# Hybrid gMLP and sparse attention step for prompt and paged decode tokens

A Trainium2 kernel in Tile, and a series of changes to it. Each change is traced through the code, then its result is given.

The kernel normalises and projects 1,024 prompt tokens and 64 sample tokens, computes compressed, window and selected attention beside the gMLP branch, and multiplies the joined result by `w_out`. Matrix products accumulate in PSUM and are evacuated by VectorE and ScalarE into SBUF tiles, while DMAs issued on `nc.sync` move inputs, outputs and scratch tensors such as `q_scr` and `b_scr`. Tiles come from pools in which all tiles of one tag share that tag's slots, and semaphores are generated from the recorded reads and writes. For the sample sequences, `page_table` is broadcast to all partitions and combined with the host constant `c_gather`, held in `onb`, to form `pg` and the gather indices. In the later stages the attention and output pieces are written under `tc.manual_schedule` for TensorE, ScalarE and VectorE.

## The inputs

The reference program's inputs, by name, type and shape:

~~~text
x_prompt: float32 [1, 1024, 1024]
x_sample: float32 [8, 8, 1024]
cache_kv: float32 [1, 640, 128, 4, 2, 64]
state_win: float32 [1, 8, 512, 2, 2, 64]
page_table: int32 [8, 64]
norm_g: float32 [1, 1024]
w_in: float32 [1, 1024, 3352]
ln_g: float32 [1, 512]
ln_b: float32 [1, 512]
w_s: float32 [1, 8, 128, 128]
b_s: float32 [1, 8, 128]
cmp_pos: float32 [1, 2, 32, 64]
w_cmp1: float32 [1, 2, 2048, 128]
b_cmp1: float32 [1, 2, 128]
w_cmp2: float32 [1, 2, 128, 64]
w_out: float32 [1, 1024, 1024]
final_g: float32 [1024]
~~~

## The kernel

This version passes the check below. Parts that the changes do not touch are left out, as marked.

~~~python
from contextlib import ExitStack
import numpy as np
import concourse.bass as bass
import concourse.tile as tile
from concourse import mybir
from concourse.masks import make_identity
from concourse._compat import with_exitstack
F32 = mybir.dt.float32
F32R = mybir.dt.float32r
BF16 = mybir.dt.bfloat16
I32 = mybir.dt.int32
AF = mybir.ActivationFunctionType
ALU = mybir.AluOpType
AX = mybir.AxisListType
PSUM = bass.MemoryType.PSUM
DRAM = bass.MemoryType.DRAM
P = 128
SEQ = 1024
NS = 64
NB = 8
TD = 8
T = NS + SEQ
NT = 9
DM = 1024
KC = DM // P
DA = 512
HD = 64
PAST = 8192
EPS = 1e-6
NEG = -1e30
SCALE = 0.125
C_U, C_V, C_ZA, C_Q, C_KV, C_G, C_ZB = 0, 512, 1024, 1536, 2048, 2816, 2840
D_IN = 3352
TGRP = [(0, 364), (364, 362), (726, 362)]
def tok_cols(t):
    return (0, NS) if t == 0 else (NS + P * (t - 1), P)
class Clock:
    LAG = 0.1
    def __init__(self):
        self.t = {"PE": 0.0, "ACT": 0.0, "DVE": 0.0, "POOL": 0.0, "DMA": 0.0}
        self.busy = 0.0
        self.written, self.used, self.home, self.turn = {}, {}, {}, {}
    @staticmethod
    def name(ap):
        return ap.tensor.name
    def place(self, ap, pool, tag, bufs):
        k = self.turn.get((pool, tag), 0)
        self.turn[pool, tag] = k + 1
        home = self.home[self.name(ap)] = (pool, tag, k % bufs)
        self.used.setdefault(home, 0.0)
    def free(self, pool, tag, bufs, ahead=0):
        return self.used.get((pool, tag, (self.turn.get((pool, tag), 0) + ahead) % bufs), 0.0)
    def ready(self, ap):
        return self.written.get(self.name(ap), 0.0)
    def issue(self, eng, took, outs, ins, after=0.0):
        names = [self.name(x) for x in ins]
        start = max([self.t[eng]] + [self.written.get(n, 0.0) for n in names]
                    + [self.used.get(self.home.get(self.name(x)), 0.0) for x in outs if eng != "PE" or
                       self.written.get(self.name(x), 0.0) == 0.0])
        end = self.t[eng] = start + took
        if eng == "PE":
            self.busy += took
        for n in names + [self.name(x) for x in outs]:
            if n in self.home:
                self.used[self.home[n]] = max(self.used[self.home[n]], end + self.LAG)
        for x in outs:
            self.written[self.name(x)] = end + after + self.LAG
class Timed:
    def __init__(self, engine, name, clock):
        self.engine, self.label, self.clock = engine, name, clock
    def __getattr__(self, op):
        fn = getattr(self.engine, op)
        if self.label == "SP" and op != "dma_start" or not callable(fn):
            return fn
        def call(*args, **kw):
            aps = [x for x in list(args) + list(kw.values()) if isinstance(x, bass.AP)]
            out = kw["out"] if "out" in kw else aps[0] if aps else None
            if out is not None:
                outs = [out] + ([kw["accum_out"]] if isinstance(kw.get("accum_out"), bass.AP) else [])
                ins = [x for x in aps if not any(x is y for y in outs)]
                self.clock.issue(*self.cost(op, out, ins, args, kw, outs))
            return fn(*args, **kw)
        return call
    def cost(self, op, out, ins, args, kw, outs):
        size = lambda x: int(np.prod([int(v) for v in x.shape[1:]]))
        n = max([size(x) for x in [out] + ins])
        if self.label == "SP":
            return "DMA", int(np.prod([int(v) for v in out.shape])) * 4 / 250e3, outs, ins, 2.5
        if self.label == "PE":
            n = size(out)
            if op == "transpose":
                return "PE", 0.86e-3 * n, outs, ins
            dt = args[1].dtype
            width = min(1.0, size(args[1]) / P)
            if dt == F32:
                return "PE", max(1.7e-3 * n * width, 0.064), outs, ins
            return "PE", max(0.46e-3 * n * width, 0.032), outs, ins
        if self.label == "DVE":
            return "DVE", 0.15 + n / 960.0, outs, ins
        if self.label == "ACT":
            return "ACT", 0.19 + n / 1400.0 + (0.2 if len(outs) > 1 else 0.0), outs, ins
        return "POOL", 0.2 + n / 400.0, outs, ins
class Pool:
    def __init__(self, pool, name, bufs, clock):
        self.pool, self.label, self.bufs, self.clock, self.count = pool, name, bufs, clock, {}
    def tile(self, shape, dtype, name, tag=None, bufs=None):
        kw = {k: v for k, v in (("tag", tag), ("bufs", bufs)) if v is not None}
        ap = self.pool.tile(shape, dtype, name=name, **kw)
        self.count[tag or name] = bufs or self.bufs
        self.clock.place(ap, self.label, tag or name, bufs or self.bufs)
        return ap
    def free(self, tag, ahead=0):
        return self.clock.free(self.label, tag, self.count.get(tag, self.bufs), ahead)
@with_exitstack
def tile_hymba_gmlp_nsa_decode_step(
# ... lines 116 to 118 left out
    w_s, b_s, cmp_pos, w_cmp1, b_cmp1, w_cmp2, w_out, final_g,
    c_cos, c_sin, c_cosT, c_sinT, c_tril, c_blk, c_caus, c_cmask, c_sumg, c_exp, c_new, c_win, c_gather,
    y_prompt, y_sample, new_kv_p, new_win_p, new_kv_s, new_win_s, new_v_s,
):
    nc = tc.nc
    clock = Clock()
    V, A, G, TE, SY = (Timed(e, n, clock) for e, n in ((nc.vector, "DVE"), (nc.scalar, "ACT"), (nc.gpsimd, "POOL"),
                                                       (nc.tensor, "PE"), (nc.sync, "SP")))
    def pool(es, name, bufs=1, space=None, side=None):
        kw = {} if space is None else {"space": space}
        if side is not None:
            kw["side"] = side
        if space is not DRAM:
            kw["reuse_waits"] = "tile"
        return Pool(es.enter_context(tc.tile_pool(name=name, bufs=bufs, **kw)), name, bufs, clock)
    kvp = new_kv_p.rearrange("l b t c h d -> (l b t) (c h d)")
# ... lines 135 to 138 left out
    q_scr = dram.tile([2, P, 4, T], F32, name="q_scr")
    b_scr = dram.tile([P, 4, T], F32, name="b_scr")
    kcv_scr = dram.tile([SEQ, 256], F32, name="kcv_scr")
    k_scr = dram.tile([SEQ, 256], F32, name="k_scr")
    a_scr = dram.tile([P, 4, T], F32, name="a_scr")
    g_scr = dram.tile([NS, 24], F32, name="g_scr")
    cp = pool(ctx, "cp")
    ident = cp.tile([P, P], F32, name="ident")
    make_identity(nc, ident)
    identb = cp.tile([P, P], BF16, name="identb")
    V.tensor_copy(identb, ident)
    pers = pool(ctx, "pers")
    vn = pers.tile([P, NT, 256], F32, name="vn")
    gates = pers.tile([P, NT, 24], F32, name="gates")
    V.memset(gates[:, 0, :], 0.0)
    qsT = pers.tile([P, 2, 4, NS], F32, name="qsT")
    idx = pers.tile([P, 4, P], I32, name="idx")
    pgt = pers.tile([NB, 64], I32, name="pgt")
    idx3 = pers.tile([P, 64, 3], I32, name="idx3")
    gs = pers.tile([P, 4, 3], F32, name="gs")
    ks_nat = pers.tile([NS, 256], F32, name="ks_nat")
    with ExitStack() as es:
# ... lines 161 to 168 left out
        xh0 = pxT.tile([P, KC, NS + T], F32R, name="xh")
        xh = xh0[:, :, NS:]
        xl = pxT.tile([P, KC, T], F32R, name="xl")
        def rstd_of(ms):
            a, b, c = (ptmp.tile([P, NT], F32, name=f"rs{i}", tag=f"rs{i}", bufs=4)[:, :ms.shape[1]] for i in range(3))
# ... lines 174 to 183 left out
        def load_w(c0, n, perm=None):
            wh, wl, splits = load_raw(c0, n, perm)
            for split in splits:
                split()
            return wh, wl
        def load_raw(c0, n, perm=None, low=(V, V)):
# ... lines 190 to 192 left out
            wh = pw.tile([P, KC, 280], F32R, name="wh", tag="wh")
            wl = pw.tile([P, KC, 280], F32R, name="wl", tag="wl")
            for half in range(2):
                raw = praw.tile([P, 4, 280], F32, name="wraw", tag="wraw")
# ... lines 197 to 203 left out
                def split(copy=A.copy, half=half, raw=raw):
                    ks = slice(half * 4, half * 4 + 4)
                    copy(wh[:, ks, :n], raw[:, :, :n])
                    low[half].tensor_tensor(wl[:, ks, :n], raw[:, :, :n], wh[:, ks, :n].bitcast(F32), op=ALU.subtract)
                splits.append(split)
            return wh, wl, splits
        def proj_tok(w, n, evac, tiles=(1, 2, 3, 4, 5, 6, 7, 8, 0)):
            wh, wl = w
            for t in tiles:
                c0, m = tok_cols(t)
                acc = psA.tile([P, 512], F32, name="acc", tag="acc")
                if t == 0:
                    for k in range(KC):
                        for ww in (wh, wl):
                            TE.matmul(acc[:, :n], xh0[:, k, 0:P], ww[:, k, :n], start=(k == 0 and ww is wh),
                                      stop=(k == KC - 1 and ww is wl))
                    both_ = ptmp.tile([NS, 280], F32, name="hilo", tag="hilo", bufs=1)
                    A.copy(both_[:, :n], acc[NS:, :n])
                    V.tensor_tensor(both_[:, :n], both_[:, :n], acc[:NS, :n], op=ALU.add)
                    evac(t, m, both_)
                    continue
                for i in range(3 * KC):
                    k, c = (i % KC, i // KC) if t == 1 else (i // 3, i % 3)
                    xx, ww = ((xh, wh), (xl, wh), (xh, wl))[c]
                    TE.matmul(acc[:, :n], xx[:, k, c0:c0 + P], ww[:, k, :n], start=(i == 0), stop=(i == 3 * KC - 1))
                evac(t, m, acc)
        with ExitStack() as es2:
            px = pool(es2, "px", 2)
            gB = px.tile([P, DM], F32, name="gB", bufs=1)
            table = ptmp.tile([P, 1], F32, name="table", bufs=1)
# ... lines 234 to 236 left out
            ss = px.tile([P, NT], F32, name="ss", bufs=1)
            V.memset(ss, 1.0)
            ss2 = px.tile([P, 1], F32, name="ss2", bufs=1)
            X = {}
            def load_x(t):
                n = tok_cols(t)[1]
                xt = px.tile([P, DM], F32, name="xt", tag="xt", bufs=4)
# ... lines 244 to 248 left out
            def square(t):
                n, (xt, cuts) = tok_cols(t)[1], X[t]
                sq = px.tile([P, DM], BF16, name="sq", tag="sq", bufs=1)
# ... lines 252 to 254 left out
            def root_a(t):
                rs = [ptmp.tile([P, NT], F32, name=f"rs{i}", tag=f"rs{i}", bufs=4)[:, :1] for i in range(3)]
# ... lines 257 to 260 left out
            def root_b(t):
                rs = X[t][2]
                A.activation(rs[2], rs[1], AF.Sqrt)
            def norm(t):
                n, (xt, cuts, rs) = tok_cols(t)[1], X[t]
                r = newton(*rs)
                xn = px.tile([P, DM], F32, name="xn", tag="xn", bufs=3)
# ... lines 268 to 270 left out
            def x_T(t):
                (c0, n), xn = tok_cols(t), X.pop(t)
                for k4 in range(2):
                    pt = psT.tile([P, 4, P], F32, name="pt", tag="pt")
# ... lines 275 to 283 left out
            def ev_kcv(t, m, acc):
                s = ptmp.tile([P, 256], F32, name="kcv", tag="kcv")
# ... lines 286 to 335 left out
            with tc.high_priority(-3000):
                onb = px.tile([P, 9], F32, name="onb", bufs=1)
                SY.dma_start(onb[:, 8:9], c_gather[:, 8:9])
                for q in range(4):
                    for m in range(4):
                        r0 = 32 * q + 8 * m
                        SY.dma_start(onb[r0:r0 + 8, 0:8],
                                     c_gather[32 * q:32 * q + 32, 0:8].rearrange("(n m) k -> m n k", m=4)[m])
                ptb = px.tile([P, P, 4], I32, name="ptb", tag="sq", bufs=1)
                SY.dma_start(ptb.rearrange("p a b -> p (a b)"),
                             page_table.rearrange("(o b) n -> o (b n)", o=1).to_broadcast([P, NB * 64]))
                ptf = px.tile([P, P, 4], F32, name="ptf", bufs=1)
                V.tensor_copy(ptf, ptb)
                pg = px.tile([P, P], F32, name="pg", bufs=1)
                V.tensor_scalar(pg, ptf[:, :, 0], onb[:, 0:1], None, op0=ALU.mult)
                for i in range(1, 4):
                    V.scalar_tensor_tensor(pg, ptf[:, :, i], onb[:, i:i + 1], pg, op0=ALU.mult, op1=ALU.add)
                for m, c in ((0, 3), (1, 6), (2, 7)):
                    V.tensor_scalar(idx3[:, :, m].rearrange("p (a e) -> p a e", e=16),
# ... lines 355 to 359 left out
        aT = pk1.tile([P, 4, T], F32, name="aT")
        cosB = late.tile([P, NT, 64], F32, name="cosB")
        sinB = late.tile([P, NT, 64], F32, name="sinB")
# ... lines 363 to 366 left out
        lngB = late.tile([P, 512], F32, name="lngB")
        lnbB = late.tile([P, 512], F32, name="lnbB")
        SY.dma_start(lngB, ln_g[0:1, :].to_broadcast([P, 512]))
        SY.dma_start(lnbB, ln_b[0:1, :].to_broadcast([P, 512]))
        tril = late.tile([P, P], F32, name="tril")
        SY.dma_start(tril, c_tril)
        blk = late.tile([NS, NS], F32, name="blk")
        SY.dma_start(blk, c_blk)
        bsB = late.tile([P, 4, P], F32, name="bsB")
# ... lines 376 to 378 left out
        v_sb = pool(es3, "pv").tile([P, NT, 512], F32, name="v_sb")
        def proj_col(w, nblk, evac):
            wh, wl = w
            for cb in range(nblk):
                for t0, n in TGRP:
                    acc = psA.tile([P, 512], F32, name="acc", tag="acc")
# ... lines 385 to 391 left out
        def ev_v(half):
            def f(t, m, acc):
                A.activation(v_sb[:m, t, half * 256:half * 256 + 256], acc[:m, :256], AF.Gelu_apprx_tanh)
            return f
        def ln_mix(t):
# ... lines 397 to 403 left out
            pm = psT.tile([P, 4, P], F32, name="pm", tag="pt")
# ... lines 405 to 415 left out
        def rope(dst, src, t, n, nh):
# ... lines 417 to 419 left out
            r1 = ptmp.tile([P, 4, 64], F32, name="r1", tag="r1")[:n, :nh]
            r2 = ptmp.tile([P, 4, 64], F32, name="r2", tag="r2")[:n, :nh]
# ... lines 422 to 425 left out
        def ev_kv(br):
            def f(t, m, acc):
                s = ptmp.tile([P, 128], F32, name="kraw", tag="kraw")
                o = ptmp.tile([P, 256], F32, name="krot", tag="krot")
                A.copy(s[:m], acc[:m, 0:128])
                A.copy(vn[:m, t, br * 128:br * 128 + 128], acc[:m, 128:256])
                kd = ks_nat[:, br * 128:br * 128 + 128] if t == 0 else o[:m, 0:128]
                rope(kd.rearrange("p (h d) -> p h d", d=64), s[:m].rearrange("p (h d) -> p h d", d=64), t, m, 2)
                V_ = vn[:m, t, br * 128:br * 128 + 128]
                if t == 0:
                    if br == 0:
                        SY.dma_start(kvs[:, 256:384], kd)
                        SY.dma_start(kvs[:, 384:512], V_)
                    else:
                        for b in range(NB):
                            SY.dma_start(wins[b, 504:512, 0:128], ks_nat[b * TD:(b + 1) * TD, 128:256])
                            SY.dma_start(wins[b, 504:512, 128:256], vn[b * TD:(b + 1) * TD, 0, 128:256])
                else:
                    r0 = (t - 1) * P
                    SY.dma_start(k_scr[r0:r0 + P, br * 128:br * 128 + 128], kd)
                    if br == 0:
                        SY.dma_start(kvp[r0:r0 + P, 256:384], kd)
                        SY.dma_start(kvp[r0:r0 + P, 384:512], V_)
                    elif r0 >= 512:
                        SY.dma_start(winp[r0 - 512:r0 - 512 + P, 0:128], kd)
                        SY.dma_start(winp[r0 - 512:r0 - 512 + P, 128:256], V_)
                if br == 1:
                    A.copy(gates[:m, t, :], acc[:m, 256:280])
# ... lines 454 to 456 left out
        wsT = late.tile([P, 8, P], F32, name="wsT")
        wsn = ptmp.tile([P, 8, P], F32, name="wsn", tag="wsn", bufs=1)
        SY.dma_start(wsn, w_s[0].rearrange("g t s -> t g s"))
        for g4 in range(2):
            pt = psT.tile([P, 4, P], F32, name="pt", tag="pt")
# ... lines 462 to 464 left out
        rep = late.tile([TD, NS], F32, name="rep")
        V.tensor_copy(rep.rearrange("s (b j) -> s b j", j=TD), ident[:TD, None, :TD].to_broadcast([TD, NB, TD]))
        pr = psT.tile([P, 512], F32, name="pr", tag="pt")
        w88 = late.tile([TD, 8, TD], F32, name="w88")
        V.tensor_copy(w88, wsT[:TD, :, :TD])
        TE.matmul(pr[:NS, :64], rep, w88.rearrange("s g t -> s (g t)"), start=True, stop=True)
        wbd = late.tile([NS, 8, NS], F32, name="wbd")
# ... lines 472 to 481 left out
        mv = late.tile([P, NT, 2], F32, name="mv")
        G.memset(mv, 1.0)
        ln_r = {}
        for g_ in ((1, 2, 3, 4, 5, 6, 7, 8), (0,)):
            for t in g_:
                n = tok_cols(t)[1]
                st = ptmp.tile([P, 6], F32, name="st", tag="st")
# ... lines 489 to 504 left out
        def ev_u(i, fn):
            def f(cb, t0, n, acc):
                s = puz.tile([P, 364], F32, name="uz", tag="uz", bufs=3)
                A.activation(s[:, :n], acc[:, :n], fn)
                a = aT[:, 2 * i + cb, t0:t0 + n]
                G.tensor_tensor(a, a, s[:, :n], op=ALU.mult)
            return f
# ... lines 512 to 516 left out
        cosT = pqT.tile([P, T], F32, name="cosT", bufs=1)
        sinT = pqT.tile([P, T], F32, name="sinT", bufs=1)
        SY.dma_start(cosT, c_cosT)
        SY.dma_start(sinT, c_sinT)
        def ev_q(i):
            def f(cb, t0, n, acc):
                g = 2 * i + cb
                q = pqT.tile([P, 364], F32, name="qT", tag="qT")[:, :n]
                sw = pqT.tile([P, 364], F32, name="qsw", tag="qsw")[:, :n]
                r = pqT.tile([P, 364], F32, name="qrT", tag="qrT")[:, :n]
                A.mul(q, acc[:, :n], SCALE)
                for k in range(4):
                    k2 = k ^ 1
                    A.mul(sw[32 * k:32 * k + 32], acc[32 * k2:32 * k2 + 32, :n], SCALE)
                G.tensor_tensor(r, q, cosT[:, t0:t0 + n], op=ALU.mult)
                G.tensor_tensor(sw, sw, sinT[:, t0:t0 + n], op=ALU.mult)
                G.tensor_tensor(r, r, sw, op=ALU.add)
                for j, x in ((0, q), (1, r)):
                    SY.dma_start(q_scr[j, :, g, t0:t0 + n], x)
                    if t0 == 0:
                        V.tensor_copy(qsT[:, j, g, :], x[:, 0:NS])
# ... lines 538 to 547 left out
        def ev_zb(i):
            def f(cb, t0, n, acc):
                s = puz.tile([P, 364], F32, name="uz", tag="uz", bufs=3)
                A.activation(s[:, :n], acc[:, :n], AF.Silu)
                SY.dma_start(b_scr[:, 2 * i + cb, t0:t0 + n], s[:, :n])
            return f
# ... lines 554 to 557 left out
    ocmp = pers2.tile([P, 4, 64], F32, name="ocmp")
    qb = pers2.tile([P, 2, NB, 64], F32, name="qb")
# ... lines 560 to 564 left out
    knT = pers2.tile([P, 2, NS], F32, name="knT")
    part_w = pers2.tile([P, 4, 2, 64], F32, name="part_w")
    st_w = pers2.tile([P, 4, 3, 2], F32, name="st_w")
    zlast = pers2.tile([P, 4, P], F32, name="zlast")
    def keys_T(kv_t, kt):
        pk = psP.tile([P, 4, P], F32, name="pk3", tag="p")
        for i in range(4):
            TE.transpose(pk[:, i, :], kv_t[:, i, 0:P], ident)
        A.copy(kt, pk.rearrange("p a t -> p (a t)"))
        return kt
    def probs_T(Pt, n, pT, copy=None):
        m = Pt.shape[1] // n
        pp_ = psP.tile([P, 4, P], F32, name="pp3", tag="p")
        for i in range(m):
            TE.transpose(pp_[:n, i, :], Pt[:, i * n:i * n + n], ident)
        (copy or V.tensor_copy)(pT[:n, :m], pp_[:n, :m])
        return [pT[:n, i, :] for i in range(m)]
    def weighted(o, pTs, vals, first, last):
        for i, pT in enumerate(pTs):
            for r in range(4):
                TE.matmul(o[r * 32:r * 32 + 32, :], pT[:, r * 32:r * 32 + 32],
                          vals[r // 2][i][:, (r % 2) * 64:(r % 2) * 64 + 64],
                          start=(first and i == 0), stop=(last and i == len(pTs) - 1), tile_position=(0, r * 32))
    with ExitStack() as es:
# ... lines 589 to 597 left out
        causb = c2.tile([P, 2, P], BF16, name="causb")
        cmask = c2.tile([P, 8, 64], F32, name="cmask")
        def load_masks():
            causf = pt2.tile([P, 2, P], F32, name="causf", tag="pc", bufs=1)
            SY.dma_start(causf, c_caus.rearrange("i q k -> q i k"))
            V.tensor_copy(causb, causf)
            SY.dma_start(cmask, c_cmask.rearrange("(t q) m -> q t m", q=P))
        imp = c2.tile([P, 512], F32, name="imp")
        sumg = c2.tile([P, 32], F32, name="sumg")
        expm = c2.tile([P, P], F32, name="expm")
# ... lines 608 to 610 left out
        pet = c2a.tile([P, 32], F32, name="pet")
        SY.dma_start(pet, cmp_pos[0].rearrange("k s (b d) -> (k s b) d", d=32))
        b1 = c2a.tile([P, 2], F32, name="b1")
        SY.dma_start(b1, b_cmp1[0].rearrange("k x -> x k"))
        pp = psP.tile([P, 512], F32, name="pp", tag="p")
        TE.transpose(pp[:32, :P], pet, ident)
        pe = c2a.tile([P, 4, 8], F32, name="pe")
        for q in range(4):
            V.tensor_copy(pe[32 * q:32 * q + 32], pp[:32, :P].rearrange("p (kr q c) -> p kr q c", q=4, c=8)[:, :, q, :])
        w2 = c2a.tile([P, 2, 64], F32, name="w2")
        SY.dma_start(w2, w_cmp2[0].rearrange("k x d -> x k d"))
        pU = c2a.tile([P, 2, 4, 4, 67], F32, name="pU", tag="kT")
# ... lines 623 to 628 left out
        for j2 in range(2):
            R = c2r.tile([P, 2, 2, 256], F32, name="Rp", tag="w1raw")
# ... lines 631 to 639 left out
        w1 = c2w.tile([P, 4, 8, P], F32, name="w1")
        pacc = psP.tile([P, 2, 2, 66], F32, name="pacc", tag="p")
# ... lines 642 to 651 left out
        bias1 = c2a.tile([P, 2], F32, name="bias1")
        V.tensor_tensor(bias1, pacc[:, :, 0, 65], b1, op=ALU.add)
        Gp = c2r.tile([P, 2, 2, 64], F32, name="Gp", tag="w1raw")
        for k in range(2):
            A.activation(Gp[:, k], pacc[:, k, :, 0:64], AF.Gelu_apprx_tanh, bias=bias1[:, k:k + 1])
        kcP = c2a.tile([P, P], F32, name="kcP")
        vcP = c2a.tile([P, P], F32, name="vcP")
        V.memset(kcP, 0.0)
        V.memset(vcP, 0.0)
        pm = psP.tile([P, 512], F32, name="pm", tag="p")
# ... lines 662 to 667 left out
        kT = c2a.tile([P, 4, SEQ], F32R, name="kT", tag="kT")
        for kt in range(8):
            if kt % 2 == 0:
                kd = c2r.tile([P, 8, 2, 64], F32, name="kd", tag="w1raw")
# ... lines 672 to 675 left out
            pk = psP.tile([P, 4, P], F32, name="pk2", tag="p")
# ... lines 677 to 682 left out
        newm = pat.tile([P, 4, NS], F32, name="newm", bufs=1)
        wmask = c2.tile([P, TD], F32, name="wmask")
        def sample_loads():
            SY.dma_start(sumg, c_sumg)
            SY.dma_start(expm, c_exp)
            SY.dma_start(newm, c_new.rearrange("r (p k) -> r p k", p=4))
            SY.dma_start(wmask, c_win)
        def sample_setup():
            pk0 = psP.tile([P, 4, P], F32, name="pk0", tag="p")
# ... lines 692 to 699 left out
        def window(p_):
            st = st_w[:, p_]
            kvw = pt2.tile([P, 2, 4, 256], F32, name="kvw", tag="G", bufs=1)
            kvt, kts = [kvw[:, b2] for b2 in range(2)], []
            for b2 in range(2):
                b = 2 * p_ + b2
                src = state_win[0, b].rearrange("t c h d -> t (c h d)")
                SY.dma_start(kvt[b2], src.rearrange("(i p) e -> p i e", p=P))
                SY.dma_start(wins[b, 0:120, :], kvt[b2][8:, 0, :])
                SY.dma_start(wins[b, 120:504, :].rearrange("(i p) e -> p i e", p=P), kvt[b2][:, 1:4, :])
            yield 0.0
            yield 0.0
            yield 0.0
            for b2 in range(2):
                kts.append(keys_T(kvt[b2], pat.tile([P, 512], F32, name="ktw", tag="WT", bufs=2)))
                yield 0.5
            pn = psP.tile([P, 512], F32, name="psn", tag="p")
            for br in range(2):
                for b2 in range(2):
                    TE.matmul(pn[b2 * 64:b2 * 64 + 64, br * NS:br * NS + NS], qb[:, 1, 2 * p_ + b2, :], knT[:, br, :],
                              start=True, stop=True)
            ps = psP.tile([P, 512], F32, name="psw", tag="p")
            for b2 in range(2):
                TE.matmul(ps[b2 * 64:b2 * 64 + 64, :], qb[:, 1, 2 * p_ + b2, :], kts[b2], start=True, stop=True)
            Sw = pat.tile([P, 512], F32, name="Sw", bufs=1)
            Sn = pat.tile([P, P], F32, name="Sn", bufs=1)
            V.tensor_tensor(Sn[:, 0:NS], pn[:, 0:NS], newm[:, p_, :], op=ALU.add)
            V.tensor_tensor(Sn[:, NS:P], pn[:, NS:P], newm[:, p_, :], op=ALU.add)
            V.reduce_max(st[:, 0], Sn.rearrange("p (a k) -> p a k", k=NS), axis=AX.X)
            V.tensor_tensor(Sw[:, 0:TD], ps[:, 0:TD], wmask, op=ALU.add)
            A.copy(Sw[:, TD:512], ps[:, TD:512])
            yield 1.2
            V.reduce_max(st[:, 1, 1:2], Sw, axis=AX.X)
            V.tensor_tensor(st[:, 0, 1:2], st[:, 0, 1:2], st[:, 1, 1:2], op=ALU.max)
            V.tensor_scalar(st[:, 2], st[:, 0], -1.0, None, op0=ALU.mult)
            s2 = pt2.tile([P, 1], F32, name="s2", tag="s2")
            A.activation(Sw, Sw, AF.Exp, bias=st[:, 2, 1:2], accum_out=s2)
            for k in range(2):
                A.activation(Sn[:, k * NS:k * NS + NS], Sn[:, k * NS:k * NS + NS], AF.Exp, bias=st[:, 2, k:k + 1],
                             accum_out=st[:, 1, k:k + 1])
            yield 0.0
            V.tensor_tensor(st[:, 1, 1:2], st[:, 1, 1:2], s2, op=ALU.add)
            pw_ = probs_T(Sw, P, pat.tile([P, 4, P], F32, name="pTw", tag="WT", bufs=2))
            pn_ = probs_T(Sn, NS, pat.tile([P, 4, P], F32, name="pTn", tag="WT", bufs=2))
            yield 0.6
            o = psP.tile([P, 512], F32, name="ow", tag="p")
            weighted(o[:, 64:128], pw_, [[kvt[b2][:, i, P:2 * P] for i in range(4)] for b2 in range(2)], True, False)
            weighted(o[:, 64:128], pn_[1:2], [[vn[:NS, 0, P:2 * P]]] * 2, False, True)
            weighted(o[:, 0:64], pn_[0:1], [[vn[:NS, 0, 0:P]]] * 2, True, True)
            yield 0.7
            V.tensor_copy(part_w[:, p_], o[:, 0:128].rearrange("p (s d) -> p s d", d=64))
        def pair_tail(p_, G2, kcT, vc):
            kc_ = pt2.tile([P, 512], F32, name="kcT", tag="kcT", bufs=2)
            pk = psP.tile([P, 512], F32, name="pk", tag="p")
# ... lines 754 to 757 left out
            vc_ = pt2.tile([P, 4, P], F32, name="vc", tag="vc", bufs=2)
            pv = psP.tile([P, 4, P], F32, name="pv", tag="p")
# ... lines 760 to 771 left out
            ps = psP.tile([P, 512], F32, name="ps", tag="p")
            for b2 in range(2):
                TE.matmul(ps[b2 * 64:b2 * 64 + 64, :], qb[:, 0, 2 * p_ + b2, :], kcT[b2], start=True, stop=True)
            sm = pt2.tile([P, 4], F32, name="sm", tag="sm")
            V.tensor_reduce(sm[:, 1:2], ps[:, 1:512], axis=AX.X, op=ALU.max, negate=True)
            pc = pt2.tile([P, 512], F32, name="pc", tag="pc", bufs=1)
# ... lines 778 to 784 left out
            pi = psP.tile([P, 512], F32, name="pi", tag="p")
            TE.matmul(pi[32 * p_:32 * p_ + 32, :], sumg, pc, start=True, stop=True)
            V.tensor_copy(imp[32 * p_:32 * p_ + 32, :], pi[32 * p_:32 * p_ + 32, :])
            ptp = psP.tile([P, 4, P], F32, name="ptp", tag="p")
            for cc in range(4):
                TE.transpose(ptp[:, cc, :], pc[:, cc * P:(cc + 1) * P], ident)
            pcT = pt2.tile([P, 4, P], F32, name="pcT", tag="pcT", bufs=1)
            A.copy(pcT, ptp)
            yield 1.4
            po = psP.tile([P, 512], F32, name="po", tag="p")
# ... lines 795 to 803 left out
        def sample_compress():
            Rt, U = {}, {}
            later = []
            def load(qi, pi):
                b, i = quarters[qi]
                R = pr.tile([P, 2, 4, 256], F32, name="R", tag="R")
# ... lines 810 to 827 left out
            def prep(qi, kv_, pi):
                if pi == 0:
                    U[qi, kv_] = pu.tile([P, 4, 4, 129], F32, name="U", tag="U")
# ... lines 831 to 854 left out
            for qi, (b, i) in enumerate(quarters):
                acc = psC.tile([P, 2, 2, P], F32, name="acc", tag="a", bufs=2)
# ... lines 857 to 878 left out
                def evac(acc=acc, b=b, i=i, kcT=kcT, vc=vc):
                    nonlocal G2
                    if i == 0:
# ... lines 882 to 885 left out
                        G2 = pt2.tile([P, 2, 2, 512], F32, name="G", tag="G", bufs=1)
# ... lines 887 to 896 left out
            scores = pt2.tile([P, 512], F32, name="scores", tag="pc", bufs=1)
# ... lines 898 to 911 left out
            for p_ in range(4):
                pb_ = psC.tile([P, 512], F32, name="pb3", tag="a", bufs=2)
# ... lines 914 to 918 left out
        def prompt_attention():
            def prep_load(n):
                qt = order[n]
                r0 = qt * P
                qcT = pq.tile([P, 4, P], F32, name="qcT", tag="qcT", bufs=2)
                SY.dma_start(qcT, q_scr[0, :, :, NS + r0:NS + r0 + P])
                qr = pq.tile([P, 4, 2, P], F32, name="qr", tag="qr", bufs=1)
# ... lines 926 to 928 left out
                zbt = zlast if qt == order[-1] else (pq if n % 2 == 0 else pat).tile(
# ... lines 930 to 932 left out
            def prep_split(Q):
                Q["qh"] = pq.tile([P, 8, P], F32R, name="qh", tag="qh", bufs=1)
                Q["ql"] = pq.tile([P, 8, P], F32R, name="ql", tag="ql", bufs=1)
# ... lines 936 to 939 left out
            class Cmp:
                def __init__(self, Q):
                    self.Q = Q
                def scores(self, h):
                    Q = self.Q
# ... lines 945 to 947 left out
                    ps = psS.tile([P, 512], F32, name="psc", tag="s")
                    for g in range(4):
                        TE.matmul(ps[:, g * P:(g + 1) * P], Q["qcT"][:, g, :], kcP, start=True, stop=True)
                    self.pcs = pcs = pat.tile([P, 8, 64], F32, name="pcs", tag="P", bufs=8)
                    V.tensor_tensor(pcs, ps.rearrange("p (a m) -> p a m", m=64),
                                    cmask[:, Q["qt"], None, :].to_broadcast([P, 8, 64]), op=ALU.add)
                    self.st = st = pat.tile([P, 3, 8], F32, name="stc", tag="stc")
# ... lines 955 to 967 left out
                def turn(self, half):
                    if half == 0:
                        return 0.0
                    pp_ = psP.tile([P, 4, P], F32, name="ppc", tag="p")
                    for g in range(4):
                        TE.transpose(pp_[:, g, :], self.pcs.rearrange("p a m -> p (a m)")[:, g * P:(g + 1) * P], ident)
                    self.pcT = pat.tile([P, 4, P], F32, name="pcTp", tag="PT", bufs=4)
                    A.copy(self.pcT, pp_)
                    return 0.5
                def values(self, half):
                    Q = self.Q
                    if half == 0:
                        return 0.0
                    Q["o"] = psO.tile([P, 4, P], F32, name="o", tag="o")
                    TE.matmul(Q["o"].rearrange("p g q -> p (g q)"), vcP, self.pcT.rearrange("p g q -> p (g q)"),
                              start=True, stop=False)
                    return 0.9
            class Att:
                def __init__(self, Q, g, br):
                    self.Q, self.g, self.br = Q, g, br
                    qt = Q["qt"]
                    self.k0 = 0 if br == 0 else max(0, qt - 4)
                    nk = (qt + 1 - self.k0) * P
                    self.chunks = [(x, min(512, nk - x)) for x in range(0, nk, 512)] if nk != 640 else [(0, 384), (384, 256)]
                    self.st = pat.tile([P, 3, 2, 2], F32, name="st", tag="st", bufs=6)
                    self.Ps, self.PTs = [], {}
                def scores(self, h):
                    Q, br, st, chunks = self.Q, self.br, self.st, self.chunks
                    gh, w_, Sx, Px = self.g * 2 + h, 0.0, [], []
                    for ci, (x0, n) in enumerate(chunks):
                        ps = psS.tile([P, 512], F32, name="ps", tag="s")
# ... lines 999 to 1013 left out
                    for ci, (x0, n) in enumerate(chunks):
                        pe_ = pat.tile([P, 512], F32, name="Pe", tag="P", bufs=8)
# ... lines 1016 to 1036 left out
                def turn(self, half):
                    units = [(ci, h) for ci in range(len(self.chunks)) for h in range(2)]
                    m, w_ = len(units) // 2, 0.0
                    for ci, h in units[half * m:half * m + m]:
                        n = self.chunks[ci][1]
                        pp_ = psP.tile([P, 4, P], F32, name="ppp", tag="p")
                        for a in range(n // P):
                            TE.transpose(pp_[:, a, :], self.Ps[h][ci][:, a * P:(a + 1) * P], ident)
                        pT = pat.tile([P, 4, P], F32, name="pT", tag="PT", bufs=4)
# ... lines 1046 to 1048 left out
                    return w_
                def values(self, half):
                    Q, g, br, w_ = self.Q, self.g, self.br, 0.0
                    two = len(self.chunks) == 2
                    for ci, (x0, n) in enumerate(self.chunks):
                        if half != (ci if two else 1):
                            continue
                        for a in range(n // P):
                            kt = self.k0 + x0 // P + a
                            last = g == 3 and br == 1 and ci == len(self.chunks) - 1 and a == n // P - 1
                            for h in range(2):
                                TE.matmul(Q["o"][h * 64:h * 64 + 64, g, :],
                                          vn[:, 1 + kt, br * 128 + h * 64:br * 128 + h * 64 + 64],
                                          self.PTs[ci, h][:, a, :], start=False, stop=last)
                            w_ += 0.22
                    return w_
            def finish(Q):
                r0 = Q["qt"] * P
                V.tensor_tensor(Q["zbt"], Q["zbt"], Q["o"], op=ALU.mult)
                if Q["qt"] != order[-1]:
                    SY.dma_start(b_scr[:, :, NS + r0:NS + r0 + P], Q["zbt"])
# ... lines 1070 to 1108 left out
        with tc.manual_schedule(engines={mybir.EngineType.PE, mybir.EngineType.Activation, mybir.EngineType.DVE}):
            while ga or gb:
                if gb and (not ga or ib * na <= ia * nb):
# ... lines 1112 to 1114 left out
                    else:
                        ib += w_ + 0.05
                else:
                    w_ = next(ga, None)
                    if w_ is None:
                        ga = None
                        tail.append(1)
                    else:
                        ia += w_
    with ExitStack() as es:
        pwo = pool(es, "pwo")
# ... lines 1126 to 1130 left out
        pbig = [pool(es, "pbig0")]
        pkv.append(pool(es, "pkv1", 8))
        pwo2 = pool(es, "pwo2", side="right")
        pbig.append(pool(es, "pbig1", side="right"))
        fgB = p3b.tile([P, DM], F32, name="fgB", bufs=1)
        woh = pwo2.tile([P, KC, DM], F32R, name="woh")
        raws, wol = [], []
        zbs = c3.tile([P, 4, NS], F32, name="zbs")
        mts = c3.tile([P, KC, NS], F32, name="mts")
        zero = c3.tile([P, 24], F32, name="zero")
        G.memset(zero, 0.0)
        both = c3.tile([P, P], F32, name="both")
        for hf in range(2):
            V.tensor_tensor(both[:, hf * 64:hf * 64 + 64], ident[:, 0:64], ident[:, 64:P], op=ALU.add)
        todo = {}
        def at(step, fn):
            todo.setdefault(step, []).append(fn)
        def big(name):
            pbig.reverse()
            return pbig[0].tile([P, DM], F32, name=name, tag="big")
        def wo_load(k):
            raw = pwo.tile([P, DM], F32, name="wor", tag="wo", bufs=KC)
# ... lines 1153 to 1159 left out
        def wo_split(k):
            raw = raws[k]
            if k:
                wol.append(pwo.tile([P, DM], F32R, name="wol", tag="wo", bufs=KC))
            else:
                wol.append(pwo1.tile([P, DM], F32R, name="wol0"))
# ... lines 1166 to 1173 left out
        class OutTile:
            def __init__(self, t):
                self.t = t
            def load(self):
                c0 = NS + (self.t - 1) * P
                self.mt = p3b.tile([P, KC, P], F32, name="mt", tag="mt", bufs=1)
                SY.dma_start(self.mt[:, 0:4], a_scr[:, :, c0:c0 + P])
                SY.dma_start(self.mt[:, 4:8], b_scr[:, :, c0:c0 + P])
            def high(self):
                self.mh = p3b.tile([P, 64 + KC * P], F32R, name="mh", tag="mh")[:, :KC * P].rearrange(
                    "p (k t) -> p k t", t=P)
                A.copy(self.mh, self.mt)
            def low(self):
                self.ml = p3b.tile([P, 64 + KC * P], F32R, name="ml", tag="ml")[:, :KC * P].rearrange(
                    "p (k t) -> p k t", t=P)
                V.tensor_tensor(self.ml, self.mt, self.mh.bitcast(F32), op=ALU.subtract)
            def residual(self):
                self.xt = big("xo")
                SY.dma_start(self.xt, x_prompt[0, (self.t - 1) * P:self.t * P, :])
            def product(self, i):
                hf, i = divmod(i, 3 * KC)
                if i == 0:
                    self.acc = psC.tile([P, 512], F32, name="yacc", tag="a", bufs=2)
# ... lines 1197 to 1200 left out
            def add(self, hf, acc):
                x = self.xt[:, hf * 512:hf * 512 + 512]
                V.tensor_tensor(x, x, acc, op=ALU.add)
            def square(self):
                junk = p3b.tile([P, DM], BF16, name="junk", tag="junk", bufs=1)
                self.ss = p3b.tile([P, 4], F32, name="ss3", tag="ss3")
                A.activation(junk, self.xt, AF.Square, accum_out=self.ss[:, 0:1])
# ... lines 1208 to 1217 left out
        class SampleTile(OutTile):
            def __init__(self):
                self.mt = mts
            def zero(self):
                self.wh = p3b.tile([P, 64 + KC * P], F32R, name="mhs", tag="mh")
                self.wl = p3b.tile([P, 64 + KC * P], F32R, name="mls", tag="ml")
# ... lines 1224 to 1228 left out
            def residual(self):
                xf = pkv[1].tile([P, 2, 512], F32, name="xf", tag="kv")
# ... lines 1231 to 1235 left out
            def split(self, ks):
                A.copy(self.mh[:, ks], mts[:, ks])
                V.tensor_tensor(self.ml[:, ks], mts[:, ks], self.mh[:, ks].bitcast(F32), op=ALU.subtract)
            def product(self, i):
                if i == 0:
                    self.acc = psC.tile([P, 512], F32, name="yaccs", tag="a", bufs=2)
# ... lines 1242 to 1249 left out
            def finish(self):
                xt, fg = self.xt, self.fg
                junk = p3b.tile([P, DM], BF16, name="junk", tag="junk", bufs=1)
                ss = p3b.tile([P, 4], F32, name="ss3", tag="ss3")
                rs = p3b.tile([P, 4], F32, name="rs3", tag="ss3")
# ... lines 1255 to 1258 left out
                tot = psP.tile([P, 512], F32, name="tot", tag="p")
# ... lines 1260 to 1271 left out
        def load(p_, e):
            tiles = []
            for b2 in range(2):
                b = 2 * p_ + b2
                kv_t = pkv[len(taken) % 12 >= 4].tile([P, 4, 256], F32, name="kv", tag="kv")
# ... lines 1277 to 1292 left out
        def start_pair(C):
            C["part"] = p3.tile([P, 16, 64], F32, name="part", tag="part", bufs=1)
            C["st"] = p3.tile([P, 4, 18], F32, name="st3", tag="st3")
        def step_a(C, e, kts):
            p_ = C["p"]
            Sx = p3.tile([P, 512], F32, name="Sx", tag="S")
            ps = psS.tile([P, 512], F32, name="pss", tag="s")
# ... lines 1300 to 1308 left out
        def exps(C, e, Sx):
            st = C["st"]
            A.activation(Sx, Sx, AF.Exp, bias=st[:, 2, e:e + 1], accum_out=st[:, 1, e:e + 1])
        def step_b(Sx):
            return probs_T(Sx, P, p3.tile([P, 4, P], F32, name="pT3", tag="pT3", bufs=3), A.copy)
        def step_c(C, e, pTs, kvt):
            vals = [[kvt[b2][:, i, P:2 * P] for i in range(4)] for b2 in range(2)]
            if e % 8 == 0:
                C["o"] = psO.tile([P, 512], F32, name="o3", tag="o")
# ... lines 1318 to 1320 left out
        def join_a(C):
            st, sw = C["st"], st_w[:, C["p"]]
            V.tensor_copy(st[:, 0, 16:17], sw[:, 0, 0:1])
            V.tensor_reduce(st[:, 3, 0:1], st[:, 0, 0:17], axis=AX.X, op=ALU.max, negate=True)
            A.activation(st[:, 2, 0:17], st[:, 0, 0:17], AF.Exp, bias=st[:, 3, 0:1])
# ... lines 1326 to 1334 left out
        def join_b2(C):
            part, st = C["part"], C["st"]
            V.tensor_tensor(part, part, st[:, 2, 0:16].unsqueeze(2).to_broadcast([P, 16, 64]), op=ALU.mult)
        def join_b3(C):
            p_, st, part, sw = C["p"], C["st"], C["part"], st_w[:, C["p"]]
            oj = p3.tile([P, 64], F32, name="oj", tag="oj")
# ... lines 1341 to 1345 left out
        def join_c(C):
            p_ = C["p"]
            pt_ = psP.tile([P, 4, P], F32, name="ptf3", tag="p")
# ... lines 1349 to 1391 left out
        def step_k(i):
            return [keys_T(kvs_[i][b2], p3.tile([P, 512], F32, name="kt3", tag="kt3", bufs=4)) for b2 in range(2)]
# ... lines 1394 to 1411 left out
        with tc.manual_schedule(engines={mybir.EngineType.PE, mybir.EngineType.Activation, mybir.EngineType.DVE}):
# ... lines 1413 to 1454 left out
            table = p3b.tile([P, 1], F32, name="table3", bufs=1)
# ... lines 1456 to 1463 left out
_INS = ['x_prompt', 'x_sample', 'cache_kv', 'state_win', 'page_table', 'norm_g', 'w_in', 'ln_g', 'ln_b',
        'w_s', 'b_s', 'cmp_pos', 'w_cmp1', 'b_cmp1', 'w_cmp2', 'w_out', 'final_g']
_OUTS = [((1, 1024, 1024), 'float32'), ((8, 8, 1024), 'float32'), ((1, 1, 1024, 4, 2, 64), 'float32'),
         ((1, 1, 512, 2, 2, 64), 'float32'), ((1, 8, 8, 4, 2, 64), 'float32'), ((1, 8, 512, 2, 2, 64), 'float32'),
         ((1, 8, 8, 512), 'float32')]
def _constants():
# ... lines 1470 to 1472 left out
    pos = np.concatenate([np.tile(PAST + np.arange(TD), NB), np.arange(SEQ)]).astype(f)
# ... lines 1474 to 1479 left out
    return {
# ... lines 1481 to 1485 left out
        "c_blk": (i[:NS, None] // TD == i[None, :NS] // TD).astype(f),
        "c_caus": np.where(np.stack([i[None, :] <= i[:, None], i[None, :] > i[:, None]]), f(0), f(NEG)),
        "c_cmask": np.where((16 * m[None, :] + 15 <= np.arange(SEQ)[:, None]) & (m[None, :] >= 1), f(0), f(NEG)),
        "c_sumg": ((i[:, None] // 32 == np.arange(32)[None, :] // 8) & (i[:, None] % 8 == np.arange(32)[None, :] % 8))
        .astype(f),
        "c_exp": ((i[:, None] % 32 // 8 == r[None, :] // 32) & (i[:, None] % 8 == r[None, :] % 8)).astype(f),
        "c_new": np.where((k[None, :256] % 64 // 8 == 2 * (k[None, :256] // 64) + r[:, None] // 64)
                          & (k[None, :256] % 8 <= r[:, None] % 8), f(0), f(NEG)),
        "c_win": np.where(np.arange(TD)[None, :] > r[:, None] % 8, f(0), f(NEG)),
        "c_gather": np.concatenate([(i[:, None] % 4 == np.arange(4)[None, :]),
                                    2 * (i[:, None] % 32 // 4 * 16 + i[:, None] // 32 * 4 + np.arange(4)[None, :]),
                                    2 * i[:, None] + 1], 1).astype(f),
    }
def kernel(**inputs):
    import concourse.bacc as _bacc
    from concourse.bass_utils import run_bass_kernel_spmd as _run
    nc = _bacc.Bacc("TRN2", target_bir_lowering=False, num_devices=1)
    arrays, args = {}, []
    given = {name: np.ascontiguousarray(inputs[name]) for name in _INS}
    given.update(_constants())
    for name, a in given.items():
        arrays[f"in_{name}_dram"] = a
        args.append(nc.dram_tensor(f"in_{name}_dram", a.shape, mybir.dt.from_np(a.dtype), kind="ExternalInput").ap())
    for i, (shape, dtype) in enumerate(_OUTS):
        dt = mybir.dt.from_np(np.dtype(dtype))
        args.append(nc.dram_tensor(f"out_{i}_dram", shape, dt, kind="ExternalOutput").ap())
    with tile.TileContext(nc) as tc:
        tile_hymba_gmlp_nsa_decode_step(tc, *args)
    r = _run(nc, [arrays], core_ids=[0])
    return tuple(r.results[0][f"out_{i}_dram"] for i in range(len(_OUTS)))
~~~

## The check

Each version is built for the chip and then run in the instruction-level simulator with its race detector on. The run must end, and the outputs must be finite and agree with the reference within bounds. A version can fail by a data race (a PSUM bank conflict among them), a semaphore race, a deadlock, NaN or inf, wrong values, a read of memory that it has not written, or a refusal by the build. The simulator fills memory that was never written with NaN and refuses most reads of bytes that still belong to an earlier tile. Tile gives a tile its slot at its first write; tiles of one tag take their slots in the order in which the code first writes them, while other ready work may be reordered; a deadlock over slots is found when the kernel is built.

## Change 1, to the kernel above

This one passes the check and is taken as given; a later change starts from it.

~~~diff
--- before.py
+++ after.py
@@ -121,16 +121,14 @@
     y_prompt, y_sample, new_kv_p, new_win_p, new_kv_s, new_win_s, new_v_s,
 ):
     nc = tc.nc
-    clock = Clock()
-    V, A, G, TE, SY = (Timed(e, n, clock) for e, n in ((nc.vector, "DVE"), (nc.scalar, "ACT"), (nc.gpsimd, "POOL"),
-                                                       (nc.tensor, "PE"), (nc.sync, "SP")))
+    V, A, G, TE, SY = nc.vector, nc.scalar, nc.gpsimd, nc.tensor, nc.sync
     def pool(es, name, bufs=1, space=None, side=None):
         kw = {} if space is None else {"space": space}
         if side is not None:
             kw["side"] = side
         if space is not DRAM:
             kw["reuse_waits"] = "tile"
-        return Pool(es.enter_context(tc.tile_pool(name=name, bufs=bufs, **kw)), name, bufs, clock)
+        return es.enter_context(tc.tile_pool(name=name, bufs=bufs, **kw))
     kvp = new_kv_p.rearrange("l b t c h d -> (l b t) (c h d)")
     kvs = new_kv_s.rearrange("l b t c h d -> (l b t) (c h d)")
     winp = new_win_p.rearrange("l b t c h d -> (l b t) (c h d)")
~~~

## Change 2, on top of change 1

~~~diff
--- before.py
+++ after.py
@@ -34,83 +34,6 @@
 TGRP = [(0, 364), (364, 362), (726, 362)]
 def tok_cols(t):
     return (0, NS) if t == 0 else (NS + P * (t - 1), P)
-class Clock:
-    LAG = 0.1
-    def __init__(self):
-        self.t = {"PE": 0.0, "ACT": 0.0, "DVE": 0.0, "POOL": 0.0, "DMA": 0.0}
-        self.busy = 0.0
-        self.written, self.used, self.home, self.turn = {}, {}, {}, {}
-    @staticmethod
-    def name(ap):
-        return ap.tensor.name
-    def place(self, ap, pool, tag, bufs):
-        k = self.turn.get((pool, tag), 0)
-        self.turn[pool, tag] = k + 1
-        home = self.home[self.name(ap)] = (pool, tag, k % bufs)
-        self.used.setdefault(home, 0.0)
-    def free(self, pool, tag, bufs, ahead=0):
-        return self.used.get((pool, tag, (self.turn.get((pool, tag), 0) + ahead) % bufs), 0.0)
-    def ready(self, ap):
-        return self.written.get(self.name(ap), 0.0)
-    def issue(self, eng, took, outs, ins, after=0.0):
-        names = [self.name(x) for x in ins]
-        start = max([self.t[eng]] + [self.written.get(n, 0.0) for n in names]
-                    + [self.used.get(self.home.get(self.name(x)), 0.0) for x in outs if eng != "PE" or
-                       self.written.get(self.name(x), 0.0) == 0.0])
-        end = self.t[eng] = start + took
-        if eng == "PE":
-            self.busy += took
-        for n in names + [self.name(x) for x in outs]:
-            if n in self.home:
-                self.used[self.home[n]] = max(self.used[self.home[n]], end + self.LAG)
-        for x in outs:
-            self.written[self.name(x)] = end + after + self.LAG
-class Timed:
-    def __init__(self, engine, name, clock):
-        self.engine, self.label, self.clock = engine, name, clock
-    def __getattr__(self, op):
-        fn = getattr(self.engine, op)
-        if self.label == "SP" and op != "dma_start" or not callable(fn):
-            return fn
-        def call(*args, **kw):
-            aps = [x for x in list(args) + list(kw.values()) if isinstance(x, bass.AP)]
-            out = kw["out"] if "out" in kw else aps[0] if aps else None
-            if out is not None:
-                outs = [out] + ([kw["accum_out"]] if isinstance(kw.get("accum_out"), bass.AP) else [])
-                ins = [x for x in aps if not any(x is y for y in outs)]
-                self.clock.issue(*self.cost(op, out, ins, args, kw, outs))
-            return fn(*args, **kw)
-        return call
-    def cost(self, op, out, ins, args, kw, outs):
-        size = lambda x: int(np.prod([int(v) for v in x.shape[1:]]))
-        n = max([size(x) for x in [out] + ins])
-        if self.label == "SP":
-            return "DMA", int(np.prod([int(v) for v in out.shape])) * 4 / 250e3, outs, ins, 2.5
-        if self.label == "PE":
-            n = size(out)
-            if op == "transpose":
-                return "PE", 0.86e-3 * n, outs, ins
-            dt = args[1].dtype
-            width = min(1.0, size(args[1]) / P)
-            if dt == F32:
-                return "PE", max(1.7e-3 * n * width, 0.064), outs, ins
-            return "PE", max(0.46e-3 * n * width, 0.032), outs, ins
-        if self.label == "DVE":
-            return "DVE", 0.15 + n / 960.0, outs, ins
-        if self.label == "ACT":
-            return "ACT", 0.19 + n / 1400.0 + (0.2 if len(outs) > 1 else 0.0), outs, ins
-        return "POOL", 0.2 + n / 400.0, outs, ins
-class Pool:
-    def __init__(self, pool, name, bufs, clock):
-        self.pool, self.label, self.bufs, self.clock, self.count = pool, name, bufs, clock, {}
-    def tile(self, shape, dtype, name, tag=None, bufs=None):
-        kw = {k: v for k, v in (("tag", tag), ("bufs", bufs)) if v is not None}
-        ap = self.pool.tile(shape, dtype, name=name, **kw)
-        self.count[tag or name] = bufs or self.bufs
-        self.clock.place(ap, self.label, tag or name, bufs or self.bufs)
-        return ap
-    def free(self, tag, ahead=0):
-        return self.clock.free(self.label, tag, self.count.get(tag, self.bufs), ahead)
 @with_exitstack
 def tile_hymba_gmlp_nsa_decode_step(
     ctx: ExitStack,
@@ -333,12 +256,7 @@
                     proj_tok(w_kv0[:2], 256, ev_kcv, (t,))
             with tc.high_priority(-3000):
                 onb = px.tile([P, 9], F32, name="onb", bufs=1)
-                SY.dma_start(onb[:, 8:9], c_gather[:, 8:9])
-                for q in range(4):
-                    for m in range(4):
-                        r0 = 32 * q + 8 * m
-                        SY.dma_start(onb[r0:r0 + 8, 0:8],
-                                     c_gather[32 * q:32 * q + 32, 0:8].rearrange("(n m) k -> m n k", m=4)[m])
+                SY.dma_start(onb, c_gather)
                 ptb = px.tile([P, P, 4], I32, name="ptb", tag="sq", bufs=1)
                 SY.dma_start(ptb.rearrange("p a b -> p (a b)"),
                              page_table.rearrange("(o b) n -> o (b n)", o=1).to_broadcast([P, NB * 64]))
@@ -1490,8 +1408,8 @@
         "c_new": np.where((k[None, :256] % 64 // 8 == 2 * (k[None, :256] // 64) + r[:, None] // 64)
                           & (k[None, :256] % 8 <= r[:, None] % 8), f(0), f(NEG)),
         "c_win": np.where(np.arange(TD)[None, :] > r[:, None] % 8, f(0), f(NEG)),
-        "c_gather": np.concatenate([(i[:, None] % 4 == np.arange(4)[None, :]),
-                                    2 * (i[:, None] % 32 // 4 * 16 + i[:, None] // 32 * 4 + np.arange(4)[None, :]),
+        "c_gather": np.concatenate([(i[:, None] % 32 // 8 == np.arange(4)[None, :]),
+                                    2 * (i[:, None] % 8 * 16 + i[:, None] // 32 * 4 + np.arange(4)[None, :]),
                                     2 * i[:, None] + 1], 1).astype(f),
     }
 def kernel(**inputs):
~~~

The change deletes the `Clock`, `Timed` and `Pool` classes, and reorders the rows of the first eight columns of `c_gather` on the host so that one DMA fills `onb`. Two things are to be checked: whether each row of `onb` holds the same nine values as after the former seventeen DMAs, and whether no remaining line refers to a deleted class.

In the version it starts from, `r0 = 32 * q + 8 * m` and `rearrange("(n m) k -> m n k", m=4)[m]` put row 32q + 4n + m of `c_gather` into partition 32q + 8m + n. The old formula gives that row a one in column m, because (4n + m) % 4 = m, and 2(16n + 4q + j) in columns 4 to 7, because (4n + m) // 4 = n. The new formula at row i = 32q + 8m + n has `i % 32 // 8` = m, `i % 8` = n and `i // 32` = q, which yields the same eight numbers. Column 8 is `2 * i[:, None] + 1` before and after. `SY.dma_start(onb, c_gather)` writes 128 × 9 = 1,152 elements, equal to the former 128 + 16 × 64, and the generated semaphore holds `pg` until they have landed.

The deleted classes were named by `Clock()`, `Timed(e, n, clock)` and `return Pool(`. The version it starts from already uses `nc.vector` and its fellows and returns `tc.tile_pool` directly, and no printed line outside the deleted block names one of these three classes.

Verdict: it passes the check.

Result: the version passed the check.

## Change 3, on top of change 2

~~~diff
--- before.py
+++ after.py
@@ -256,7 +256,12 @@
                     proj_tok(w_kv0[:2], 256, ev_kcv, (t,))
             with tc.high_priority(-3000):
                 onb = px.tile([P, 9], F32, name="onb", bufs=1)
-                SY.dma_start(onb, c_gather)
+                SY.dma_start(onb[:, 8:9], c_gather[:, 8:9])
+                for q in range(4):
+                    for m in range(4):
+                        r0 = 32 * q + 8 * m
+                        SY.dma_start(onb[r0:r0 + 8, 0:8],
+                                     c_gather[32 * q:32 * q + 32, 0:8].rearrange("(n m) k -> m n k", m=4)[m])
                 ptb = px.tile([P, P, 4], I32, name="ptb", tag="sq", bufs=1)
                 SY.dma_start(ptb.rearrange("p a b -> p (a b)"),
                              page_table.rearrange("(o b) n -> o (b n)", o=1).to_broadcast([P, NB * 64]))
~~~

The change replaces the single DMA into `onb` with one for column 8 and sixteen that take every fourth row of `c_gather` for columns 0 to 7. Two things are to be checked: whether the DMAs together write every element of `onb` that is read, and whether each partition of `onb` receives the `c_gather` row computed for that partition.

The DMA of `onb[:, 8:9]` writes 128 elements, and sixteen DMAs of `onb[r0:r0 + 8, 0:8]` write 64 each. With q and m from 0 to 3, `r0 = 32 * q + 8 * m` takes every multiple of 8 up to 120, so all 128 × 9 = 1,152 elements are written and none stays unwritten.

The source `rearrange("(n m) k -> m n k", m=4)[m]` sends row 32q + 4n + m to partition 32q + 8m + n. The host formula already has the final order: `i % 32 // 8` for the page and `i % 8` for the offset, at row i for partition i. The rows are therefore permuted a second time. Partition 8 (m = 1, n = 0) receives row 1: its one stands in column 0 instead of 1, and its offsets are 32 + 2j instead of 2j. Only (0, 0) and (3, 7) map to themselves, so 120 of 128 partitions are wrong.

In partition 8 `pg` then picks entry 4a where 4a + 1 is due. Every entry is a valid page, so nothing is refused; the sample attention reads misplaced cache rows and `y_sample` is wrong.

Verdict: it gives wrong values.

Result: the version gave wrong values.

~~~text
output 0 (1, 1024, 1024): relative error 7.000e-07 (under 2e-2 is asked for); farthest at (0, 177, 603): 2.2333385944366455 for 2.2333600521087646
output 1 (8, 8, 1024): relative error 4.893e-01 (under 2e-2 is asked for); farthest at (2, 2, 534): 4.674310684204102 for -3.98533296585083
output 2 (1, 1, 1024, 4, 2, 64): relative error 4.863e-07 (under 2e-2 is asked for); farthest at (0, 0, 170, 3, 0, 26): -2.9462645053863525 for -2.9462695121765137
output 3 (1, 1, 512, 2, 2, 64): relative error 4.935e-07 (under 2e-2 is asked for); farthest at (0, 0, 103, 0, 0, 13): -2.433444023132324 for -2.4334404468536377
output 4 (1, 8, 8, 4, 2, 64): relative error 4.830e-07 (under 2e-2 is asked for); farthest at (0, 1, 5, 0, 0, 3): 1.5934852361679077 for 1.5934813022613525
[cut]
~~~

## Change 4, on top of change 2

~~~diff
--- before.py
+++ after.py
@@ -1408,8 +1408,8 @@
         "c_new": np.where((k[None, :256] % 64 // 8 == 2 * (k[None, :256] // 64) + r[:, None] // 64)
                           & (k[None, :256] % 8 <= r[:, None] % 8), f(0), f(NEG)),
         "c_win": np.where(np.arange(TD)[None, :] > r[:, None] % 8, f(0), f(NEG)),
-        "c_gather": np.concatenate([(i[:, None] % 32 // 8 == np.arange(4)[None, :]),
-                                    2 * (i[:, None] % 8 * 16 + i[:, None] // 32 * 4 + np.arange(4)[None, :]),
+        "c_gather": np.concatenate([(i[:, None] % 4 == np.arange(4)[None, :]),
+                                    2 * (i[:, None] % 32 // 4 * 16 + i[:, None] // 32 * 4 + np.arange(4)[None, :]),
                                     2 * i[:, None] + 1], 1).astype(f),
     }
 def kernel(**inputs):
~~~

The change computes the first eight columns of `c_gather` with a different row order on the host and leaves the single DMA into `onb` as it is. Two things are to be checked: whether columns 0 to 3 of `onb` select in `pg` the page that belongs to each partition, and whether columns 4 to 7 hold the offsets that go with that partition.

`SY.dma_start(onb, c_gather)` copies row i straight to partition i. `ptb` holds the 512 page-table entries as [P, 128, 4], and `pg` sums `ptf[:, :, i]` times `onb[:, i:i + 1]`, so the one among columns 0 to 3 selects entry 4a + i. In the version it starts from that column is `i % 32 // 8`; now it is `i % 4`. Partition 1 selects entry 4a + 1 where 4a is due, and partition 8 selects 4a where 4a + 1 is due.

Columns 4 to 7 held `2 * (i[:, None] % 8 * 16 + ...)` and now hold `2 * (i[:, None] % 32 // 4 * 16 + ...)`. Partition 1 goes from 32 + 2j to 2j, and partition 8 from 2j to 64 + 2j. Page and offset are both right only where i % 32 is 0 or 31, that is in 8 of 128 partitions. The new formula suits a copy that regroups rows by their number modulo 4, and no such copy is left in this code.

All pages and offsets stay within their former ranges, so nothing is refused and the numbers are finite. The cached rows sit in the wrong partitions, and the sample attention gives a wrong `y_sample`; the prompt path does not use `page_table`.

Verdict: it gives wrong values.

Result: the version gave wrong values.

~~~text
output 0 (1, 1024, 1024): relative error 7.000e-07 (under 2e-2 is asked for); farthest at (0, 177, 603): 2.2333385944366455 for 2.2333600521087646
output 1 (8, 8, 1024): relative error 4.950e-01 (under 2e-2 is asked for); farthest at (1, 3, 144): 1.7225092649459839 for -5.7704596519470215
output 2 (1, 1, 1024, 4, 2, 64): relative error 4.863e-07 (under 2e-2 is asked for); farthest at (0, 0, 170, 3, 0, 26): -2.9462645053863525 for -2.9462695121765137
output 3 (1, 1, 512, 2, 2, 64): relative error 4.935e-07 (under 2e-2 is asked for); farthest at (0, 0, 103, 0, 0, 13): -2.433444023132324 for -2.4334404468536377
output 4 (1, 8, 8, 4, 2, 64): relative error 4.830e-07 (under 2e-2 is asked for); farthest at (0, 1, 5, 0, 0, 3): 1.5934852361679077 for 1.5934813022613525
[cut]
~~~
